# A change to a kernel

A Trainium2 kernel in Tile. Each change is traced through the code before it is run; then its result is given, and at the end why.

## The inputs

From the reference program:

~~~python
D_MODEL = 1024
BATCH = 1
SEQ = 256
DEPTH = 2
N_HEADS = 16
N_KV_HEADS = 4
HEAD_DIM = D_MODEL // N_HEADS
GROUP = N_HEADS // N_KV_HEADS
QKV_DIM = (N_HEADS + 2 * N_KV_HEADS) * HEAD_DIM
ROT_DIM = HEAD_DIM // 4
ROPE_THETA = 500000.0
MOBA_BLOCK = 256
MOBA_TOPK = 3
MOBA_QCHUNK = 16
SWA_WINDOW = 128
D_FF = 3584
N_EXPERTS = 8
TOP_K = 2
PLE_DIM = 256
LN_EPS = 1e-5
N_EVEN = (DEPTH + 1) // 2
N_ODD = DEPTH // 2
kernel_name = "moba_swa_sink_deepnorm_moe_hybrid"
_drawn_inputs = setup_inputs
def setup_inputs(seed: int = 0) -> dict:
    key = jax.random.key(seed)
    ks = jax.random.split(key, 20)
    f32 = jnp.float32
    beta = (8.0 * DEPTH) ** -0.25
    def nrm(k, shape, fan_in, scale=1.0):
        return jax.random.normal(k, shape, f32) * (scale * fan_in ** -0.5)
    x = jax.random.normal(ks[0], (BATCH, SEQ, D_MODEL), f32)
    p = jax.random.normal(ks[1], (DEPTH, BATCH, SEQ, PLE_DIM), f32)
    positions = jnp.broadcast_to(jnp.arange(SEQ, dtype=jnp.int32)[None, :], (BATCH, SEQ))
    w_qkv = nrm(ks[2], (DEPTH, D_MODEL, QKV_DIM), D_MODEL)
    w_o = nrm(ks[3], (DEPTH, N_HEADS * HEAD_DIM, D_MODEL), N_HEADS * HEAD_DIM, beta)
    ln_mix_g = 1.0 + 0.05 * jax.random.normal(ks[4], (DEPTH, D_MODEL), f32)
    ln_mix_b = 0.02 * jax.random.normal(ks[5], (DEPTH, D_MODEL), f32)
    ln_ffn_g = 1.0 + 0.05 * jax.random.normal(ks[6], (DEPTH, D_MODEL), f32)
    ln_ffn_b = 0.02 * jax.random.normal(ks[7], (DEPTH, D_MODEL), f32)
    sinks = 0.5 * jax.random.normal(ks[8], (N_ODD, N_HEADS), f32)
    w_ffn_gate = nrm(ks[9], (N_EVEN, D_MODEL, D_FF), D_MODEL)
    w_ffn_up = nrm(ks[10], (N_EVEN, D_MODEL, D_FF), D_MODEL)
    w_ffn_down = nrm(ks[11], (N_EVEN, D_FF, D_MODEL), D_FF, beta)
    w_router = nrm(ks[12], (N_ODD, D_MODEL, N_EXPERTS), D_MODEL)
    w_exp_gate = nrm(ks[13], (N_ODD, N_EXPERTS, D_MODEL, D_FF), D_MODEL)
    w_exp_up = nrm(ks[14], (N_ODD, N_EXPERTS, D_MODEL, D_FF), D_MODEL)
    w_exp_down = nrm(ks[15], (N_ODD, N_EXPERTS, D_FF, D_MODEL), D_FF, beta)
    w_ple_proj = nrm(ks[16], (DEPTH, PLE_DIM, D_MODEL), PLE_DIM, 0.5)
    w_ple_gate = nrm(ks[17], (DEPTH, D_MODEL, D_MODEL), D_MODEL)
    return {"x": x, "p": p, "positions": positions, "w_qkv": w_qkv, "w_o": w_o,
            "ln_mix_g": ln_mix_g, "ln_mix_b": ln_mix_b, "ln_ffn_g": ln_ffn_g, "ln_ffn_b": ln_ffn_b,
            "sinks": sinks, "w_ffn_gate": w_ffn_gate, "w_ffn_up": w_ffn_up, "w_ffn_down": w_ffn_down,
            "w_router": w_router, "w_exp_gate": w_exp_gate, "w_exp_up": w_exp_up, "w_exp_down": w_exp_down,
            "w_ple_proj": w_ple_proj, "w_ple_gate": w_ple_gate}
def setup_inputs(seed=0):
    import zlib
    import numpy as np
    out = dict(_drawn_inputs(seed))
    spreads = {}
    factors = {'sinks': 8.0}
    for name, (base, spread) in spreads.items():
        noise = np.random.default_rng([zlib.crc32(name.encode()), seed]).standard_normal(out[name].shape)
        drawn = base * np.exp(spread * noise) if base else spread * noise
        out[name] = __import__('jax').numpy.asarray(drawn.astype(out[name].dtype))
    for name, factor in factors.items():
        out[name] = (out[name] * factor).astype(out[name].dtype)
    return out
~~~

## The kernel

This version passes the check below. Parts that the changes do not touch are left out, as marked.

~~~python
import math
from contextlib import ExitStack, contextmanager
import numpy as np
import concourse.bass as bass
import concourse.tile as tile
from concourse import mybir
from concourse._compat import with_exitstack
from concourse.masks import make_identity
F32 = mybir.dt.float32
F32R = mybir.dt.float32r
BF16 = mybir.dt.bfloat16
I32 = mybir.dt.int32
U32 = mybir.dt.uint32
AF = mybir.ActivationFunctionType
ALU = mybir.AluOpType
AX = mybir.AxisListType
PSUM = bass.MemoryType.PSUM
P = 128
D = 1024
S = 256
NT = S // P
KD = D // P
NH, NKV, DH = 16, 4, 64
NQ = NH * DH
NK = NKV * DH
QKV = NQ + 2 * NK
ROT = DH // 4
HALF = ROT // 2
THETA = 500000.0
DFF = 3584
NE = 8
PLE = 256
DEPTH = 2
EPS = 1e-5
ALPHA = (2.0 * DEPTH) ** 0.25
NEG = -1e30
CB = 512
NFC = DFF // CB
C = 128
RAW, HL = 3, 4
PIECE = 1024
Q_PIECE = 512
WO_PIECE = 1024
PM = 2
OWN_FIRST = True
LAZY = True
XLO = "v"
FP = 512
SGC = True
NB = 1
PRE = "vvv"
POST = "gvgv"
LP = 512
LP2 = 512
TF = True
def ENG(nc, e):
    return {"v": nc.vector, "g": nc.gpsimd}[e]
ACT_PT = True
E1_ON = True
@with_exitstack
def trunk(ctx: ExitStack, tc: tile.TileContext, a: dict, out: bass.AP):
    nc = tc.nc
    const = ctx.enter_context(tc.tile_pool(name="const", bufs=1))
    act = ctx.enter_context(tc.tile_pool(name="act", bufs=1))
    wraw = ctx.enter_context(tc.tile_pool(name="wraw", bufs=1))
    whl = ctx.enter_context(tc.tile_pool(name="whl", bufs=1))
    ps = ctx.enter_context(tc.tile_pool(name="ps", bufs=1, space=PSUM))
    def acc_bank(name):
        return ps.tile([P, CB], F32, tag="acc", bufs=4, name=name)
    def gu_bank(name):
        return ps.tile([P, CB], F32, tag="gu", bufs=2, name=name)
    def tr_bank(name):
        return ps.tile([P, CB], F32, tag="tr", bufs=2, name=name)
    def dram(t, offset, ap):
        return bass.AP(tensor=t.tensor, offset=t.offset + offset, ap=ap)
    rings = [(wraw, "raw", RAW, whl, "", HL)]
    turn = {"raw": 0, "hl": 0}
    def ring_slot(kind):
        n = turn[kind]
        turn[kind] += 1
        sizes = [r[:3] if kind == "raw" else r[3:] for r in rings]
        if kind == "hl" and OWN_FIRST:
            sizes.reverse()
        k = n % sum(z[2] for z in sizes)
        for z in sizes:
            if k < z[2]:
                return z
            k -= z[2]
    def own_ring(pool, nraw, nhl):
        rings.append((pool, "xraw", nraw, pool, "x", nhl))
        turn["raw"] = turn["hl"] = 0
    def drop_ring():
        rings.pop()
        turn["raw"] = turn["hl"] = 0
    def w_load(src, row0, nk, width, col0, cols, name, parts=1):
        pool, tag, size = ring_slot("raw")
        raw = pool.tile([P, 2048], F32, tag=tag, bufs=size, name=f"raw_{name}")
        m = nk // parts
        for i in range(parts):
            nc.sync.dma_start(
                raw[:, i * m * cols:(i + 1) * m * cols].rearrange("p (k c) -> p k c", c=cols),
                dram(src, (row0 + i * m * P) * width + col0, [[width, P], [P * width, m], [1, cols]]),
            )
        return raw, nk, cols, name
    def w_parts(loaded, piece):
        raw, nk, cols, name = loaded
        pool, tag, size = ring_slot("hl")
        hi = pool.tile([P, 2048], F32R, tag=tag + "hi", bufs=size, name=f"hi_{name}")
        lo = pool.tile([P, 2048], F32R, tag=tag + "lo", bufs=size, name=f"lo_{name}")
        n = nk * cols
        pieces = [slice(i * piece, (i + 1) * piece) for i in range(n // piece)]
        def high(i):
            cs = pieces[i]
            nc.scalar.activation(hi[:, cs], raw[:, cs], AF.Copy)
        def low(i, on=nc.vector):
            cs = pieces[i]
            on.tensor_tensor(lo[:, cs], raw[:, cs], hi[:, cs].bitcast(F32), op=ALU.subtract)
        return (hi[:, :n].rearrange("p (k c) -> p k c", c=cols),
                lo[:, :n].rearrange("p (k c) -> p k c", c=cols)), high, low
    def w_split(loaded, piece=PIECE, on=None):
        unit, high, low = w_parts(loaded, piece)
        for i in range(loaded[1] * loaded[2] // piece):
            high(i)
            low(i, on or nc.vector)
        return unit
    def w_unit(*args, parts=1, piece=PIECE, on=None):
        return w_split(w_load(*args, parts=parts), piece, on)
    def mm3(o, xh, xl, wh, wl, start, stop):
        nc.tensor.matmul(o, xh, wh, start=start, stop=False)
        nc.tensor.matmul(o, xh, wl, start=False, stop=False)
        nc.tensor.matmul(o, xl, wh, start=False, stop=stop)
    def split_psum(hi, lo, src):
        nc.scalar.activation(hi, src, AF.Copy)
        nc.vector.tensor_tensor(lo, src, hi.bitcast(F32), op=ALU.subtract)
    @contextmanager
    def in_order(engines=("PE", "DVE", "Activation", "Pool")):
        traced = nc.cur_bb.bb.instructions
        start = len(traced)
        yield
        for e in engines:
            last = None
            for ins in traced[start:]:
                if ins.engine == getattr(mybir.EngineType, e):
                    if last is not None:
                        tc.add_manual_dep(ins, last.name, mybir.DependencyInfo(
                            mybir.DependencyClass.NoSync, mybir.DependencyReason.DATA), reason="in_order")
                    last = ins
    x = []
    for t in range(NT):
        xt = act.tile([P, D], F32, tag=f"x{t}", name=f"x_in{t}")
        nc.sync.dma_start(xt, a["x"][0, t * P:(t + 1) * P, :])
        x.append(xt)
    ident = const.tile([P, P], F32, name="ident")
    make_identity(nc, ident)
    identb = const.tile([P, P], BF16, name="identb")
    nc.vector.tensor_copy(identb, ident)
    posi = const.tile([P, NT], I32, name="posi")
    nc.sync.dma_start(posi, a["positions"].rearrange("b (t p) -> p (b t)", p=P))
    m_own = const.tile([P, P], BF16, name="m_own")
    nc.gpsimd.memset(m_own, 0.0)
    nc.gpsimd.affine_select(m_own, m_own, pattern=[[-1, P]], compare_op=ALU.is_ge, fill=NEG,
                            base=0, channel_multiplier=1)
    m_two = []
    for i in range(DEPTH):
        m = const.tile([P, 2, P], BF16, name=f"m_two{i}")
        nc.gpsimd.memset(m, 0.0)
        if i % 2 == 1:
            nc.gpsimd.affine_select(m[:, 0, :], m[:, 0, :], pattern=[[1, P]],
                                    compare_op=ALU.is_gt, fill=NEG, base=0, channel_multiplier=-1)
        nc.gpsimd.affine_select(m[:, 1, :], m[:, 1, :], pattern=[[-1, P]],
                                compare_op=ALU.is_ge, fill=NEG, base=0, channel_multiplier=1)
        m_two.append(m)
    mhalf = const.tile([P, 1], F32, name="mhalf")
    nc.vector.memset(mhalf, -0.5)
    inv = (np.float32(1.0) / np.power(np.float32(THETA), np.arange(0, ROT, 2, dtype=np.float32) / np.float32(ROT))).astype(np.float32)
    invt = const.tile([P, NT, HALF], F32, name="invt")
    for j in range(HALF):
        nc.vector.memset(invt[:, :, j:j + 1], float(inv[j]))
    cosd = const.tile([P, NT, 2, HALF], F32, name="cosd")
    sinn = const.tile([P, NT, 2, HALF], F32, name="sinn")
    def rope_tables():
        posf = const.tile([P, NT], F32, name="posf")
        nc.vector.tensor_copy(posf, posi)
        ang = const.tile([P, NT, HALF], F32, name="ang")
        nc.vector.tensor_tensor(ang, invt, posf[:, :, None].to_broadcast([P, NT, HALF]), op=ALU.mult)
        w = [const.tile([P, NT, HALF], F32, name=f"rw{i}") for i in range(4)]
# ... lines 187 to 189 left out
        def cut(v, bits):
            m, e = math.frexp(v)
            return math.ldexp(math.floor(m * 2.0 ** bits), e - bits)
# ... lines 193 to 213 left out
    rope_tables()
    def transposed(xt, t, name, bank=None):
        hi, lo = x_parts(t, name)
        for h in range(2):
            transpose_half(xt, hi, lo, h, (bank or tr_bank)(f"pt_{name}{t}{h}"))
        return hi, lo
    def x_parts(t, name):
        return [act.tile([P, KD, P], F32R, tag=f"xT{s}", bufs=2, name=f"xT{s}_{name}{t}") for s in "hl"]
    def transpose_half(xt, hi, lo, h, pt):
        for k in range(4):
            nc.tensor.transpose(pt[:, k * P:(k + 1) * P], xt[:, (4 * h + k) * P:(4 * h + k + 1) * P], ident)
        v = pt.rearrange("p (k t) -> p k t", k=4)
        split_psum(hi[:, 4 * h:4 * h + 4, :], lo[:, 4 * h:4 * h + 4, :], v)
    def ln_params(g, b, i):
        lg = act.tile([P, D], F32, tag="lng", name="lng")
        lb = act.tile([P, D], F32, tag="lnb", name="lnb")
        nc.sync.dma_start(lg, dram(g, i * D, [[0, P], [1, D]]))
        nc.sync.dma_start(lb, dram(b, i * D, [[0, P], [1, D]]))
        return lg, lb
    def ln_tiles(t):
        return (act.tile([P, 2, nc.vector.BN_STATS_DIM], F32, tag=f"st{t}", name="st"),
                act.tile([P, 4], F32, tag=f"mv{t}", name="mv"))
    def ln_stats(st, z, c):
        nc.vector.bn_stats(st[:, c, :], z[:, c * CB:(c + 1) * CB])
    def ln_scale(st, mv):
        nc.vector.bn_aggr(mv[:, 0:2], st.rearrange("p a b -> p (a b)"))
        nc.vector.tensor_scalar(mv[:, 2:3], mv[:, 1:2], EPS, None, op0=ALU.add)
        nc.gpsimd.tensor_tensor(mv[:, 3:4], mv[:, 2:3], mhalf, op=ALU.pow)
    def ln_center(z, xo, mv, lg, cs):
        nc.vector.scalar_tensor_tensor(xo[:, cs], z[:, cs], mv[:, 0:1], lg[:, cs], op0=ALU.subtract, op1=ALU.mult)
    def ln_shift(xo, mv, lb, cs):
        nc.vector.scalar_tensor_tensor(xo[:, cs], xo[:, cs], mv[:, 3:4], lb[:, cs], op0=ALU.mult, op1=ALU.add)
    halves = [slice(c * CB, (c + 1) * CB) for c in range(2)]
    def layer_norm(z, lg, lb, xo, t):
        st, mv = ln_tiles(t)
        for c in range(2):
            ln_stats(st, z, c)
        ln_scale(st, mv)
        for cs in halves:
            ln_center(z, xo, mv, lg, cs)
            ln_shift(xo, mv, lb, cs)
    def new_x(t, name):
        return act.tile([P, D], F32, tag=f"x{t}", name=f"{name}{t}")
    def ple_operands(i):
        pv = act.tile([P, NT, 2, P], F32, tag="z0", name=f"p{i}")
        w = act.tile([P, NT, 2, 2, P], F32R, tag="z1", name=f"pT{i}")
        nc.sync.dma_start(pv, a["p"][i, 0].rearrange("(t q) (k c) -> q t k c", t=NT, k=2))
        for t in range(NT):
            pt = tr_bank(f"plt{i}{t}")
            for k in range(2):
                nc.tensor.transpose(pt[:, k * P:(k + 1) * P], pv[:, t, k, :], ident)
            split_psum(w[:, t, 0], w[:, t, 1], pt[:, :2 * P].rearrange("p (k t) -> p k t", k=2))
        return [(w[:, t, 0], w[:, t, 1]) for t in range(NT)]
    def ple_proj(i, pT, unit):
        wh, wl = unit
        pj = {}
        for t in range(NT):
            for c in range(2):
                b = acc_bank(f"pj{i}{t}{c}")
                for k in range(2):
                    cs = slice(c * CB, (c + 1) * CB)
                    mm3(b, pT[t][0][:, k, :], pT[t][1][:, k, :], wh[:, k, cs], wl[:, k, cs], k == 0, k == 1)
                s = act.tile([P, CB], F32, tag=f"pj{t}{c}", name=f"pj{t}{c}")
                nc.scalar.activation(s, b, AF.Copy)
                pj[t, c] = s
        return pj
    def mixer(i, x, xT):
        odd = i % 2 == 1
        with tc.tile_pool(name=f"mix{i}", bufs=1, reuse_waits="tile") as mp:
            lg, lb = ln_params(a["ln_mix_g"], a["ln_mix_b"], i)
            wq, wo = a["w_qkv"], a["w_o"]
            kT = [(mp.tile([P, 2, 2, S], F32R, name=f"kTh{h}"), mp.tile([P, 2, 2, S], F32R, name=f"kTl{h}"))
                  for h in range(2)]
            kz = [mp.tile([P, NKV, 3 * DH], F32, tag=f"kz{t}", name=f"kz{t}") for t in range(NT)]
            v = [mp.tile([P, NK], F32, tag=f"v{t}", name=f"v{t}") for t in range(NT)]
            for t in range(NT):
                nc.gpsimd.memset(kz[t], 0.0)
            if odd:
                sk = mp.tile([P, NH], F32, name="sk")
                nc.sync.dma_start(sk, dram(a["sinks"], (i // 2) * NH, [[0, P], [1, NH]]))
            def q_units(j):
                src = dram(wq, i * D * QKV, [[1, 1]])
                return [w_unit(src, h * 4 * P, 4, QKV, j * CB, CB, f"qkv{i}{j}{h}", piece=Q_PIECE) for h in range(2)]
            def project(j, us, t):
                b = gu_bank(f"qkv{i}{j}{t}")
                for k in range(KD):
                    wh, wl = us[k // 4]
                    mm3(b, xT[t][0][:, k, :], xT[t][1][:, k, :], wh[:, k % 4, :], wl[:, k % 4, :],
                        k == 0, k == KD - 1)
                return b
            def rope(xv, nh, t, name):
                tmp = mp.tile([P, 8, 2, HALF], F32, tag="rtmp", bufs=2, name="rtmp")
                r = xv[:, :, 0:ROT].rearrange("p h (a d) -> p h a d", a=2)
                for s in range(2):
                    nc.vector.tensor_tensor(
                        tmp[:, :nh, s, :], r[:, :, 1 - s, :],
                        sinn[:, t, None, s, :].to_broadcast([P, nh, HALF]), op=ALU.mult)
                for s in range(2):
                    nc.vector.tensor_tensor(
                        r[:, :, s, :], r[:, :, s, :],
                        cosd[:, t, None, s, :].to_broadcast([P, nh, HALF]), op=ALU.mult)
                nc.vector.tensor_tensor(r, r, tmp[:, :nh], op=ALU.add)
            def keys(t, kv):
                nc.vector.tensor_copy(kz[t][:, :, DH:2 * DH], kv[:, 0:NK].rearrange("p (g d) -> p g d", g=NKV))
                nc.scalar.activation(v[t], kv[:, NK:2 * NK], AF.Copy)
                rope(kz[t][:, :, DH:2 * DH], NKV, t, "k")
            def key_parts(h):
                kTh, kTl = kT[h]
                for t in range(NT):
                    pt = tr_bank(f"kt{i}{h}{t}")
                    for gg in range(2):
                        for b in range(2):
                            c0 = DH if b == 0 else 0
                            nc.tensor.transpose(pt[:, (2 * gg + b) * P:(2 * gg + b + 1) * P],
                                                kz[t][:, 2 * h + gg, c0:c0 + P], ident)
                    split_psum(kTh[:, :, :, t * P:(t + 1) * P], kTl[:, :, :, t * P:(t + 1) * P],
                               pt.rearrange("p (g b t) -> p g b t", g=2, b=2))
            aTs, qT, PT = {}, {}, {}
            def queries(h, t, bank):
                q = mp.tile([P, 8, DH], F32, tag="q", bufs=2, name="q")
                nc.scalar.activation(q.rearrange("p h d -> p (h d)"), bank, AF.Copy, scale=DH ** -0.5)
                rope(q, 8, t, "q")
                qTh = mp.tile([P, 4, P], F32R, tag="qTh", bufs=2, name="qTh")
                qTl = mp.tile([P, 4, P], F32R, tag="qTl", bufs=2, name="qTl")
                pt = tr_bank(f"qt{i}{h}{t}")
                for pr in range(4):
                    nc.tensor.transpose(pt[:, pr * P:(pr + 1) * P],
                                        q[:, 2 * pr:2 * pr + 2, :].rearrange("p h d -> p (h d)"), ident)
                split_psum(qTh, qTl, pt.rearrange("p (k t) -> p k t", k=4))
                qT[h, t] = qTh, qTl
            def scores(h, t, bank, pool):
                nkey = (t + 1) * P
                hb = CB // nkey
                qTh, qTl = qT[h, t]
                kTh, kTl = kT[h]
                sb = pool(f"s{i}{h}{t}{bank}")
                mask = m_own if t == 0 else m_two[i].rearrange("p a k -> p (a k)")
                npair = hb // 2
                for pp in range(npair):
                    pr = bank * npair + pp
                    g = pr // 2
                    o = sb[:, pp * 2 * nkey:(pp + 1) * 2 * nkey].rearrange("p (b k) -> p b k", b=2)
                    nc.tensor.matmul(o, qTh[:, pr, :], kTh[:, g, :, 0:nkey], start=pp == 0, stop=False)
                    nc.tensor.matmul(o, qTh[:, pr, :], kTl[:, g, :, 0:nkey], start=False, stop=False)
                    nc.tensor.matmul(o, qTl[:, pr, :], kTh[:, g, :, 0:nkey], start=False, stop=False)
                nc.tensor.matmul(sb, identb, mask[:, None, :].to_broadcast([P, hb, nkey]), start=False, stop=True)
                h0 = h * 8 + bank * hb
                s3 = sb.rearrange("p (h k) -> p h k", h=hb)
                sm = mp.tile([P, 3, 4], F32, tag="sm", bufs=4, name="sm")
                nm, su, rs = sm[:, 0, :hb], sm[:, 1, :hb], sm[:, 2, :hb]
                nc.vector.tensor_reduce(nm, s3, axis=AX.X, op=ALU.max, negate=True)
                if odd:
                    es = mp.tile([P, 4], F32, tag="es", bufs=4, name="es")
                    nc.vector.scalar_tensor_tensor(nm, sk[:, h0:h0 + hb], -1.0, nm, op0=ALU.mult, op1=ALU.min)
                    nc.vector.tensor_tensor(es[:, :hb], sk[:, h0:h0 + hb], nm, op=ALU.add)
                    nc.scalar.activation(es[:, :hb], es[:, :hb], AF.Exp)
                pm = mp.tile([P, CB], F32, tag="pm", bufs=PM, name="pm")
                for hh in range(hb):
                    nc.scalar.activation(pm[:, hh * nkey:(hh + 1) * nkey], s3[:, hh, :], AF.Exp,
                                         bias=nm[:, hh:hh + 1], accum_out=su[:, hh:hh + 1])
                if odd:
                    nc.vector.tensor_tensor(su, su, es[:, :hb], op=ALU.add)
                nc.vector.reciprocal(rs, su)
                for hh in range(hb):
                    nc.vector.tensor_scalar(pm[:, hh * nkey:(hh + 1) * nkey], pm[:, hh * nkey:(hh + 1) * nkey],
                                            rs[:, hh:hh + 1], None, op0=ALU.mult)
                pt = tr_bank(f"pt{i}{h}{t}{bank}")
                for b in range(4):
                    nc.tensor.transpose(pt[:, b * P:(b + 1) * P], pm[:, b * P:(b + 1) * P], ident)
                w = mp.tile([P, 4, P], F32, tag="pT", bufs=4, name="pT")
                (nc.scalar.copy if bank % 2 or ACT_PT else nc.vector.tensor_copy)(w.rearrange("p b t -> p (b t)"), pt)
                PT[h, t, bank] = w
            def values(h, t):
                hb = CB // ((t + 1) * P)
                if h == 0:
                    aTs[t] = [mp.tile([P, KD, P], F32R, name=f"aT{s}{t}") for s in "hl"]
                ob = tr_bank(f"o{i}{h}{t}")
                for pr in range(4):
                    for kt in range(t + 1):
                        for b in range(2):
                            hl = 2 * pr + b
                            bank, hh = hl // hb, hl % hb
                            g = (h * 8 + hl) // 4
                            nc.tensor.matmul(ob[b * DH:(b + 1) * DH, pr * P:(pr + 1) * P],
                                             v[kt][:, g * DH:(g + 1) * DH], PT[h, t, bank][:, hh * (t + 1) + kt, :],
                                             start=kt == 0, stop=kt == t)
                split_psum(aTs[t][0][:, 4 * h:4 * h + 4, :], aTs[t][1][:, 4 * h:4 * h + 4, :],
                           ob.rearrange("p (k t) -> p k t", k=4))
            def attend(h, t, pools):
                n = 2 * (t + 1)
                for bank in range(n):
                    scores(h, t, bank, pools[bank])
                values(h, t)
            warm = mp.tile([P, 1], F32, name="warm")
            nc.scalar.activation(warm, mhalf, AF.Exp)
            kvu, q0u = q_units(2), q_units(0)
            for t in range(NT):
                keys(t, project(2, kvu, t))
            qb = [project(0, q0u, t) for t in range(NT)]
            q1u = q_units(1)
            pp = w_unit(dram(a["w_ple_proj"], i * PLE * D, [[1, 1]]), 0, 2, D, 0, D, f"pp{i}", piece=WO_PIECE)
            src = dram(wo, i * D * D, [[1, 1]])
            us = {(h, c): w_unit(src, h * 4 * P, 4, D, c * CB, CB, f"wo{i}{h}{c}", piece=WO_PIECE)
# ... lines 417 to 420 left out
            key_parts(1)
            pT = ple_operands(i)
            attend(0, 0, [acc_bank] * 2)
            attend(0, 1, [acc_bank] * 4)
            qb = [project(1, q1u, t) for t in range(NT)]
            queries(1, 0, qb[0])
            queries(1, 1, qb[1])
            pj = ple_proj(i, pT, pp)
            attend(1, 0, [gu_bank] * 2)
            attend(1, 1, [gu_bank, gu_bank, acc_bank, acc_bank])
            ob = {}
            for t in range(NT):
                for c in range(2):
                    ob[t, c] = acc_bank(f"ob{i}{t}{c}")
                for h in range(2):
                    for c in range(2):
                        wh, wl = us[h, c]
                        for k in range(4):
                            mm3(ob[t, c], aTs[t][0][:, 4 * h + k, :], aTs[t][1][:, 4 * h + k, :],
                                wh[:, k, :], wl[:, k, :], h == 0 and k == 0, h == 1 and k == 3)
            xo = []
            for t in range(NT):
                z = act.tile([P, D], F32, tag=f"z{t}", name=f"z{t}")
# ... lines 444 to 450 left out
    def buffers(fp):
        return {k: [fp.tile([P, CB], F32, name=f"{k}{n}") for n in range(2)] for k in ("sg", "h")}
    def gate_up(hb, wg, wu, off, f, toks, name, by_token=False, on=None):
        us = {}
        for m, w in (("g", wg), ("u", wu)):
# ... lines 456 to 461 left out
        for m, n in order:
            xh, xl = toks[n]
            b = gu_bank(f"{m}{name}{f}{n}")
            for k in range(KD):
                wh, wl = us[m][k // 4]
                mm3(b, xh[:, k, :], xl[:, k, :], wh[:, k % 4, :], wl[:, k % 4, :], k == 0, k == KD - 1)
            if m == "g":
                sg[n] = hb["sg"][(f + n) % 2]
                nc.scalar.activation(sg[n], b, AF.Silu)
            else:
                hs[n] = hb["h"][(f + n) % 2]
                nc.vector.tensor_tensor(hs[n], b, sg[n], op=ALU.mult)
        return hs
    def h_parts(fp, hv, name, bufs=2):
        pt = tr_bank(f"ht{name}")
        for j in range(4):
            nc.tensor.transpose(pt[:, j * P:(j + 1) * P], hv[:, j * P:(j + 1) * P], ident)
        return h_split(fp, pt, bufs)
    def h_split(fp, pt, bufs):
        hh = fp.tile([P, 4, P], F32R, tag="hTh", bufs=bufs, name="hTh")
        hl = fp.tile([P, 4, P], F32R, tag="hTl", bufs=bufs, name="hTl")
        split_psum(hh, hl, pt.rearrange("p (k t) -> p k t", k=4))
        return hh, hl
    def down_units(wd, off, f, name):
        src = dram(wd, off, [[1, 1]])
        return [w_unit(src, f * CB + h * 2 * P, 2, D, 0, D, f"d{name}{f}{h}") for h in range(2)]
    def down(ob, parts, us, f):
        for k in range(4):
            for c in range(2):
                down_step(ob, parts, us, f, k, c)
    def down_step(ob, parts, us, f, k, c, by_col=False):
        hh, hl = parts
        if by_col:
            wh, wl = (v[:, k, :] for v in us[c])
        else:
            wh, wl = (v[:, k % 2, halves[c]] for v in us[k // 2])
        mm3(ob[c], hh[:, k, :], hl[:, k, :], wh, wl, f == 0 and k == 0, f == NFC - 1 and k == 3)
    def residual(x, ob, t):
        z = act.tile([P, D], F32, tag=f"z{t}", name=f"z{t}")
        for c in range(2):
            cs = slice(c * CB, (c + 1) * CB)
            nc.vector.scalar_tensor_tensor(z[:, cs], x[t][:, cs], ALPHA, ob[c], op0=ALU.mult, op1=ALU.add)
        return z
    def dense_ffn(i, x, xT):
# ... lines 506 to 508 left out
        with tc.tile_pool(name=f"ffn{i}", bufs=1, reuse_waits="tile") as fp:
# ... lines 510 to 513 left out
            for f in range(NFC):
                hs = gate_up(hb, a["w_ffn_gate"], a["w_ffn_up"], off, f, xT, f"f{i}", f in (0, NFC - 1))
                if prev is not None:
                    us = down_units(a["w_ffn_down"], off, f - 1, f"f{i}")
                    for t in range(NT):
# ... lines 519 to 530 left out
    iota1 = const.tile([P, C], F32, name="iota1")
    nc.gpsimd.iota(iota1, pattern=[[1, C]], base=1, channel_multiplier=0, allow_small_or_imprecise_dtypes=True)
    iota8 = const.tile([P, NE], F32, name="iota8")
    nc.gpsimd.iota(iota8, pattern=[[1, NE]], base=0, channel_multiplier=0, allow_small_or_imprecise_dtypes=True)
    before = const.tile([P, P], BF16, name="before")
    nc.gpsimd.memset(before, 1.0)
    nc.gpsimd.affine_select(before, before, pattern=[[1, P]], compare_op=ALU.is_gt, fill=0.0,
                            base=0, channel_multiplier=-1)
    ones = const.tile([P, P], BF16, name="ones")
    nc.gpsimd.memset(ones, 1.0)
    def router_parts(j):
        wr = const.tile([P, KD, NE], F32, name="wr")
        nc.sync.dma_start(wr, a["w_router"][j].rearrange("(k p) e -> p k e", p=P))
        wrh = const.tile([P, KD, NE], F32R, name="wrh")
        wrl = const.tile([P, KD, NE], F32R, name="wrl")
        nc.scalar.activation(wrh, wr, AF.Copy)
        nc.vector.tensor_tensor(wrl, wr, wrh.bitcast(F32), op=ALU.subtract)
        return wrh, wrl
    def route(i, xT, rp, wrh, wrl):
# ... lines 550 to 558 left out
        lT = rp.tile([NE, NT * P], F32, name="lT")
# ... lines 560 to 563 left out
        for t in range(NT):
            lgt = rp.tile([P, NE], F32, name=f"lgt{t}")
            nc.vector.tensor_copy(lgt, pq[:, t * P:t * P + NE])
            mx = rp.tile([P, 8], F32, name=f"mx{t}")
            ix = rp.tile([P, 8], U32, name=f"ix{t}")
            nc.vector.max_with_indices(out_max=mx, out_indices=ix, in_=lgt)
            ixf = rp.tile([P, 2], F32, name=f"ixf{t}")
            nc.vector.tensor_copy(ixf, ix[:, 0:2])
            w = rp.tile([P, 4], F32, name=f"w{t}")
# ... lines 573 to 577 left out
            oh = rp.tile([P, 2, NE], F32, name=f"oh{t}")
            for s in range(2):
                nc.vector.tensor_scalar(oh[:, s, :], iota8, ixf[:, s:s + 1], None, op0=ALU.is_equal)
            sb = rp.tile([P, NE], BF16, name=f"sb{t}")
            nc.vector.tensor_tensor(sb, oh[:, 0, :], oh[:, 1, :], op=ALU.add)
            g = rp.tile([P, NE], F32, name=f"g{t}")
# ... lines 584 to 591 left out
            p1 = rp.tile([P, NE], F32, name=f"p1{t}")
# ... lines 593 to 597 left out
        most = rp.tile([P, 1], F32, name="most")
        nc.vector.tensor_reduce(most, pc[:, :NE], axis=AX.X, op=ALU.max)
        mosti = rp.tile([P, 1], I32, name="mosti")
        nc.vector.tensor_copy(mosti, most)
        return gates, pos1, mosti
    def moe(i, x, xT, router, pj):
        j = i // 2
        y = [act.tile([P, D], F32, tag=f"z{t}", name=f"y{t}") for t in range(NT)]
        with tc.tile_pool(name=f"route{i}", bufs=1, reuse_waits="tile") as rp:
# ... lines 607 to 612 left out
            def first_gate(t):
                b = gu_bank(f"ge00{t}")
                for k in range(KD):
                    wh, wl = us0[k // 4]
                    mm3(b, xT[t][0][:, k, :], xT[t][1][:, k, :], wh[:, k % 4, :], wl[:, k % 4, :], k == 0, k == KD - 1)
                return b
            def h_buffers():
                got = {}
                for t, n in enumerate(("sg", "h")):
                    b = act.tile([P, 2, CB], F32, tag=f"x{t}", name=n)
                    got[n] = [b[:, 0, :], b[:, 1, :]]
                return got
# ... lines 625 to 627 left out
            for t in range(NT):
                hi = rp.tile([P, D], F32R, name=f"xhi{t}")
                lo = rp.tile([P, D], F32R, name=f"xlo{t}")
                nc.scalar.activation(hi, x[t], AF.Copy)
                (nc.vector if XLO == "v" else nc.gpsimd).tensor_tensor(lo, x[t], hi.bitcast(F32), op=ALU.subtract)
                xs.append((hi, lo))
            gb.append(first_gate(1))
# ... lines 635 to 639 left out
            def first_chunk(e0):
                xh, xl, _, pe = e0
                g = acc_bank("sgg")
                for t in range(NT):
                    nc.tensor.matmul(g, pe[t].bitcast(F32), hb["sg"][t], start=t == 0, stop=t == NT - 1)
                nc.scalar.activation(hb["h"][1], g, AF.Copy)
                b = gu_bank("ue00")
                for k in range(KD):
                    wh, wl = first_u[k // 4]
                    mm3(b, xh[:, k, :], xl[:, k, :], wh[:, k % 4, :], wl[:, k % 4, :], k == 0, k == KD - 1)
                nc.vector.tensor_tensor(hb["h"][0], b, hb["h"][1], op=ALU.mult)
                return [hb["h"][0]]
            def gather(fp, e, p1):
                pe = []
                for t in range(NT):
                    q = fp.tile([P, C], F32R, tag=f"pe{t}", bufs=2, name=f"pe{t}")
# ... lines 656 to 658 left out
                for s in range(2):
                    g = act.tile([P, KD, P], F32R, tag=("xTh", "xTl")[s], bufs=2, name=f"xe{s}_{e}")
                    for h in range(2):
# ... lines 662 to 668 left out
                        if s == 0:
                            nc.scalar.activation(dst, pg, AF.Copy)
                        else:
                            nc.vector.tensor_copy(dst, pg)
                    out2.append(g)
# ... lines 674 to 676 left out
                peT = fp.tile([P, NT, P], F32R, tag="peT", bufs=2, name="peT")
                nc.scalar.activation(peT.rearrange("p a b -> p (a b)"), pt[:, :NT * P], AF.Copy)
                return out2[0], out2[1], peT, pe
            def scatter_parts(fp, ob, c):
                oh = fp.tile([P, CB], F32R, tag="oh", bufs=1, name="oh")
                ol = fp.tile([P, CB], F32R, tag="ol", bufs=1, name="ol")
                split_psum(oh, ol, ob[c])
                return oh, ol
            def scatter_mm(sp, peT, parts, t):
                for n, o in enumerate(parts):
                    nc.tensor.matmul(sp, peT[:, t, :], o, start=n == 0, stop=n == 1)
            def scatter_add(sp, e, peT, parts, c, t):
                scatter_mm(sp, peT, parts, t)
                scatter_sum(sp, e, c, t)
            def scatter_sum(sp, e, c, t):
                nc.vector.scalar_tensor_tensor(y[t][:, halves[c]], sp, gates[t][:, e:e + 1], y[t][:, halves[c]],
                                               op0=ALU.mult, op1=ALU.add)
            def scatter(fp, e, ob, peT):
                for c in range(2):
                    parts = scatter_parts(fp, ob, c)
                    for t in range(NT):
                        scatter_add(tr_bank(f"sp{e}{c}{t}"), e, peT, parts, c, t)
            def experts(fp, p1, name, first=None):
# ... lines 700 to 702 left out
                def finish(prev):
                    pe, pf, parts, ob = prev
                    us = down_units(a["w_exp_down"], (j * NE + pe) * D * DFF, pf, f"{name}{pe}")
                    down(ob, parts, us, pf)
                    return (pe, ob) if pf == NFC - 1 else None
                for e in range(NE):
                    xh, xl = got[e][:2]
                    off = (j * NE + e) * D * DFF
                    ob = [acc_bank(f"eo{name}{e}{c}") for c in range(2)]
                    for f in range(NFC):
                        ready = first is not None and e == 0 and f == 0
                        if ready:
                            hs = first(got[0])
                        else:
                            hs = gate_up(hb, a["w_exp_gate"], a["w_exp_up"], off, f, [(xh, xl)], f"{name}{e}",
                                         on=nc.gpsimd if E1_ON and first is not None and e == 0 and f == 1 else None)
                        if pend is not None:
                            scatter(fp, pend[0], pend[1], got[pend[0]][2])
                            pend = None
                        if prev is not None:
                            pend = finish(prev)
                        parts = h_parts(fp, hs[0], f"{name}{e}{f}")
                        prev = (e, f, parts, ob)
                        if f == 3 and e + 1 < NE:
                            got[e + 1] = gather(fp, e + 1, p1)
                if first is not None:
                    return prev[2], prev[3], got[NE - 1][2]
                pend = finish(prev)
                scatter(fp, pend[0], pend[1], got[pend[0]][2])
            def ending(parts, ob, peT, oparts, xo, sig):
                e, f = NE - 1, NFC - 1
                src = dram(a["w_exp_down"], (j * NE + e) * D * DFF, [[1, 1]])
                blocks = [(src, f * CB, 4, D, c * CB, CB, f"dl{c}") for c in range(2)]
                raws = [w_load(*b, parts=n) for b, n in zip(blocks + ple_gate_blocks(i), (1, 2, 1, 1, 1, 1))]
                (st0, mv0), (st1, mv1) = (ln_tiles(t) for t in range(NT))
                xh = [x_parts(t, f"c{i}") for t in range(NT)]
                sp = [[tr_bank(f"sl0{c}") for c in range(2)], [gu_bank(f"sl1{c}") for c in range(2)]]
                pool = nc.gpsimd
                with in_order():
                    turn["hl"] = 1
                    us = [w_split(raws[0])]
                    for k in range(4):
                        down_step(ob, parts, us, f, k, 0, True)
                    turn["hl"] = 0
                    us.append(w_split(raws[1]))
                    pg = [w_parts(r, CB) for r in raws[2:5]]
                    o0 = oparts(ob, 0)
# ... lines 750 to 753 left out
                    for k in range(2):
                        down_step(ob, parts, us, f, k, 1, True)
                    scatter_add(sp[0][0], e, peT, o0, 0, 0)
                    scatter_mm(sp[1][0], peT, o0, 1)
                    low[0](1)
                    for k in range(2, 4):
                        down_step(ob, parts, us, f, k, 1, True)
                    o1 = oparts(ob, 1)
                    ln_stats(st0, y[0], 0)
                    scatter_add(sp[0][1], e, peT, o1, 1, 0)
                    scatter_mm(sp[1][1], peT, o1, 1)
                    ln_stats(st0, y[0], 1)
                    low[0](2, pool)
                    low[0](3, pool)
                    for m in (1, 2):
                        for n in range(4):
                            high[m](n)
                    low[1](0, pool)
                    ln_scale(st0, mv0)
                    for n in range(1, 4):
                        low[1](n, pool)
                    for cs in halves:
                        ln_center(y[0], xo[0], mv0, lg, cs)
# ... lines 777 to 781 left out
                    transpose_half(xo[0], *xh[0], 1, tr_bank("c01"))
                    turn["hl"] = 1
                    pg.append(w_parts(raws[5], CB))
                    units = [p[0] for p in pg]
                    for n in range(4):
                        pg[3][1](n)
                    for n in range(4):
                        low[2](n)
                        pg[3][2](n, pool)
                    for c in range(2):
                        ln_stats(st1, y[1], c)
                    ln_scale(st1, mv1)
                    b = [acc_bank(f"pl{c}") for c in range(2)]
                    gate_mm(b[0], xh[0], units[:2], range(KD))
                    s = gate_sigmoid(b[0], sig(0, 0))
                    gate_mm(b[1], xh[0], units[2:], range(5))
# ... lines 798 to 801 left out
                    for h in range(2):
                        transpose_half(xo[1], *xh[1], h, gu_bank(f"c1{h}"))
                    gate_mm(b[1], xh[0], units[2:], range(5, KD))
                    gate_out(xo, 0, halves[0], s, pj[0, 0], True)
                    gate_out(xo, 0, halves[1], gate_sigmoid(b[1], sig(0, 1)), pj[0, 1], True)
                    ple_token(xo, 1, xh[1], pj, units, sig, True)
                return units
            def finish(us, sig):
                xo = []
                for t in range(NT):
                    xn = new_x(t, "xf")
                    layer_norm(y[t], lg, lb, xn, t)
                    xo.append(xn)
                for t in range(NT):
                    ple_token(xo, t, transposed(xo[t], t, f"c{i}"), pj, us, sig, True)
            lg, lb = ln_params(a["ln_ffn_g"], a["ln_ffn_b"], i)
            with tc.tile_pool(name=f"moe{i}", bufs=1, reuse_waits="tile") as fp:
                def sig(t, c):
                    return fp.tile([P, CB], F32, tag=("oh", "ol")[c], bufs=1, name="sig")
# ... lines 821 to 823 left out
                with tc.If(nc.values_load(most[0:1, 0:1], min_val=0, max_val=S) > C):
                    standing = rings.pop(0)
                    turn["raw"] = turn["hl"] = 0
                    hb = h_buffers()
                    pos2 = []
                    for t in range(NT):
                        q = fp.tile([P, NE], F32, name=f"pos2{t}")
# ... lines 831 to 836 left out
    def ple_gate_blocks(i):
        src = dram(a["w_ple_gate"], i * D * D, [[1, 1]])
        return [(src, h * 4 * P, 4, D, c * CB, CB, f"pg{i}{c}{h}") for c in range(2) for h in range(2)]
    def gate_mm(b, xT, units, ks):
        xh, xl = xT
        for u in range(2):
            steps = [k for k in ks if k // 4 == u]
            wh, wl = units[u]
            for k in steps:
                nc.tensor.matmul(b, xh[:, k, :], wh[:, k % 4, :], start=k == 0, stop=False)
                nc.tensor.matmul(b, xh[:, k, :], wl[:, k % 4, :], start=False, stop=False)
            for k in steps:
                nc.tensor.matmul(b, xl[:, k, :], wh[:, k % 4, :], start=False, stop=k == KD - 1)
    def gate_sigmoid(b, s):
        nc.scalar.activation(s, b, AF.Sigmoid)
        return s
    def gate_out(x, t, cs, s, pj, emit):
        nc.vector.tensor_tensor(s, s, pj, op=ALU.mult)
        nc.vector.tensor_tensor(x[t][:, cs], s, x[t][:, cs], op=ALU.add)
        if emit:
            nc.sync.dma_start(out[0, t * P:(t + 1) * P, cs], x[t][:, cs])
    def ple_token(x, t, xT, pj, us, sig, emit):
        for c in range(2):
            s = sig(t, c)
            parts = 2 if emit and (t, c) == (NT - 1, 1) else 1
            n = CB // parts
            for m in range(parts):
                b = acc_bank(f"pg{t}{c}{m}")[:, :n]
                cs = slice(m * n, (m + 1) * n)
                gate_mm(b, xT, [[w[:, :, cs] for w in u] for u in us[2 * c:2 * c + 2]], range(KD))
                gate_sigmoid(b, s[:, cs])
                gate_out(x, t, slice(c * CB + m * n, c * CB + (m + 1) * n), s[:, cs], pj[t, c][:, cs], emit)
    xT = [transposed(x[t], t, "a") for t in range(NT)]
    for i in range(DEPTH):
# ... lines 871 to 877 left out
        else:
# ... lines 879 to 881 left out
            for t in range(NT):
                ple_token(x, t, xT[t], pj, us, lambda t, c: act.tile([P, CB], F32, tag=f"z{t}", name="sig"), False)
            xT = [transposed(x[t], t, f"d{i}") for t in range(NT)]
_INS = ["x", "p", "positions", "w_qkv", "w_o", "ln_mix_g", "ln_mix_b", "ln_ffn_g", "ln_ffn_b", "sinks",
        "w_ffn_gate", "w_ffn_up", "w_ffn_down", "w_router", "w_exp_gate", "w_exp_up", "w_exp_down",
        "w_ple_proj", "w_ple_gate"]
def kernel(**inputs):
# ... lines 889 to 892 left out
    for name in _INS:
        v = np.ascontiguousarray(inputs[name])
        arrays[f"in_{name}_dram"] = v
        aps[name] = nc.dram_tensor(f"in_{name}_dram", v.shape, mybir.dt.from_np(v.dtype), kind="ExternalInput").ap()
    out = nc.dram_tensor("out_0_dram", (1, S, D), F32, kind="ExternalOutput").ap()
# ... lines 898 to 902 left out
~~~

## The check

Each version is built for the chip and then run in the instruction-level simulator with its race detector on. The run must end, and the outputs must be finite and agree with the reference within bounds. A version can fail by a data race, a semaphore race, a deadlock, NaN or inf, wrong values, a read of memory that it has not written, or a refusal by the build. The simulator fills memory that was never written with NaN and refuses most reads of bytes that still belong to an earlier tile. Tile gives a tile its slot at its first write; tiles of one tag take their slots in the order in which the code first writes them, while other ready work may be reordered; a deadlock over slots is found when the kernel is built.

## Change 1, to the kernel above

~~~diff
--- before.py
+++ after.py
@@ -42,6 +42,8 @@
 Q_PIECE = 512
 WO_PIECE = 1024
 PM = 2
+KEEP = True
+POOL = False
 OWN_FIRST = True
 LAZY = True
 XLO = "v"
@@ -56,7 +58,7 @@
 def ENG(nc, e):
     return {"v": nc.vector, "g": nc.gpsimd}[e]
 ACT_PT = True
-E1_ON = True
+E1_ON = False
 @with_exitstack
 def trunk(ctx: ExitStack, tc: tile.TileContext, a: dict, out: bass.AP):
     nc = tc.nc
@@ -92,15 +94,17 @@
     def drop_ring():
         rings.pop()
         turn["raw"] = turn["hl"] = 0
+    def keep(ins):
+        return tc.keep_in_program_order(ins) if KEEP else ins
     def w_load(src, row0, nk, width, col0, cols, name, parts=1):
         pool, tag, size = ring_slot("raw")
         raw = pool.tile([P, 2048], F32, tag=tag, bufs=size, name=f"raw_{name}")
         m = nk // parts
         for i in range(parts):
-            nc.sync.dma_start(
+            keep(nc.sync.dma_start(
                 raw[:, i * m * cols:(i + 1) * m * cols].rearrange("p (k c) -> p k c", c=cols),
                 dram(src, (row0 + i * m * P) * width + col0, [[width, P], [P * width, m], [1, cols]]),
-            )
+            ))
         return raw, nk, cols, name
     def w_parts(loaded, piece):
         raw, nk, cols, name = loaded
@@ -285,11 +289,11 @@
             kT = [(mp.tile([P, 2, 2, S], F32R, name=f"kTh{h}"), mp.tile([P, 2, 2, S], F32R, name=f"kTl{h}"))
                   for h in range(2)]
             kz = [mp.tile([P, NKV, 3 * DH], F32, tag=f"kz{t}", name=f"kz{t}") for t in range(NT)]
-            v = [mp.tile([P, NK], F32, tag=f"v{t}", name=f"v{t}") for t in range(NT)]
+            v = act.tile([P, NT, NK], F32, tag="z1", name="v")
             for t in range(NT):
                 nc.gpsimd.memset(kz[t], 0.0)
             if odd:
-                sk = mp.tile([P, NH], F32, name="sk")
+                sk = const.tile([P, NH], F32, name="sk")
                 nc.sync.dma_start(sk, dram(a["sinks"], (i // 2) * NH, [[0, P], [1, NH]]))
             def q_units(j):
                 src = dram(wq, i * D * QKV, [[1, 1]])
@@ -315,7 +319,7 @@
                 nc.vector.tensor_tensor(r, r, tmp[:, :nh], op=ALU.add)
             def keys(t, kv):
                 nc.vector.tensor_copy(kz[t][:, :, DH:2 * DH], kv[:, 0:NK].rearrange("p (g d) -> p g d", g=NKV))
-                nc.scalar.activation(v[t], kv[:, NK:2 * NK], AF.Copy)
+                nc.scalar.activation(v[:, t, :], kv[:, NK:2 * NK], AF.Copy)
                 rope(kz[t][:, :, DH:2 * DH], NKV, t, "k")
             def key_parts(h):
                 kTh, kTl = kT[h]
@@ -329,6 +333,9 @@
                     split_psum(kTh[:, :, :, t * P:(t + 1) * P], kTl[:, :, :, t * P:(t + 1) * P],
                                pt.rearrange("p (g b t) -> p g b t", g=2, b=2))
             aTs, qT, PT = {}, {}, {}
+            if not LAZY:
+                for t in range(NT):
+                    aTs[t] = [mp.tile([P, KD, P], F32R, name=f"aT{s}{t}") for s in "hl"]
             def queries(h, t, bank):
                 q = mp.tile([P, 8, DH], F32, tag="q", bufs=2, name="q")
                 nc.scalar.activation(q.rearrange("p h d -> p (h d)"), bank, AF.Copy, scale=DH ** -0.5)
@@ -385,7 +392,7 @@
                 PT[h, t, bank] = w
             def values(h, t):
                 hb = CB // ((t + 1) * P)
-                if h == 0:
+                if LAZY and h == 0:
                     aTs[t] = [mp.tile([P, KD, P], F32R, name=f"aT{s}{t}") for s in "hl"]
                 ob = tr_bank(f"o{i}{h}{t}")
                 for pr in range(4):
@@ -395,7 +402,7 @@
                             bank, hh = hl // hb, hl % hb
                             g = (h * 8 + hl) // 4
                             nc.tensor.matmul(ob[b * DH:(b + 1) * DH, pr * P:(pr + 1) * P],
-                                             v[kt][:, g * DH:(g + 1) * DH], PT[h, t, bank][:, hh * (t + 1) + kt, :],
+                                             v[:, kt, g * DH:(g + 1) * DH], PT[h, t, bank][:, hh * (t + 1) + kt, :],
                                              start=kt == 0, stop=kt == t)
                 split_psum(aTs[t][0][:, 4 * h:4 * h + 4, :], aTs[t][1][:, 4 * h:4 * h + 4, :],
                            ob.rearrange("p (k t) -> p k t", k=4))
@@ -404,7 +411,7 @@
                 for bank in range(n):
                     scores(h, t, bank, pools[bank])
                 values(h, t)
-            warm = mp.tile([P, 1], F32, name="warm")
+            warm = const.tile([P, 1], F32, tag="warm", name="warm")
             nc.scalar.activation(warm, mhalf, AF.Exp)
             kvu, q0u = q_units(2), q_units(0)
             for t in range(NT):
@@ -737,7 +744,7 @@
                 (st0, mv0), (st1, mv1) = (ln_tiles(t) for t in range(NT))
                 xh = [x_parts(t, f"c{i}") for t in range(NT)]
                 sp = [[tr_bank(f"sl0{c}") for c in range(2)], [gu_bank(f"sl1{c}") for c in range(2)]]
-                pool = nc.gpsimd
+                pool = nc.gpsimd if POOL else nc.vector
                 with in_order():
                     turn["hl"] = 1
                     us = [w_split(raws[0])]
~~~

### Trace

1. The diff, hunk by hunk.
 - Constants: `KEEP = True` and `POOL = False` are new. `LAZY` already exists as True.
 - `E1_ON = False`: the `on=` argument to `gate_up` becomes None everywhere.
 - `keep`: wraps each weight DMA of `w_load` in `tc.keep_in_program_order`. The buffers are the raw ring slots.
 - `v`: two tiles in `mp` become one `act` tile [128, 2, 256] F32, tag "z1", which has one buffer.
 - `sk`: moves from `mp` to `const`.
 - `keys`: writes `v[:, t, :]`.
 - `aTs`: an eager branch under `not LAZY`, and `if LAZY and h == 0` in `values`.
 - `values`: reads `v[:, kt, g * DH:(g + 1) * DH]`.
 - `warm`: moves to `const`, tag "warm".
 - `ending`: `pool` becomes `nc.vector`.

2. `E1_ON = False`. The expression `on=nc.gpsimd if E1_ON and ... else None` now yields None. In `w_split`, `low(i, on or nc.vector)` then runs on the Vector engine. The operands are raw, hi and lo in SBUF. Part of `gate_up` is left out, so how it forwards `on` is not seen, but None is already what every other trip passes.

3. `keep`. Under `KEEP`, the result of `nc.sync.dma_start` goes into `tc.keep_in_program_order(ins)`. The return value is dropped at the call site. Neither the Trainium skill nor the printed code describes this method. By its name it constrains the order of weight DMAs on one queue, an order the ring slots already follow, since tiles of one tag are first written in code order. Whether it exists cannot be settled from the printed lines, so no verdict rests on it.

4. `sk` and `warm`. `sk` is [128, 16] F32, 64 bytes per partition, created only in the odd layer, so once. The DMA writes it, and `scores` reads it only under `if odd`, the same condition. `warm` is 4 bytes, created in layer 0 and again in layer 1 on one slot. The second write waits for the release of the first, whose only accessor is the Exp activation before it. No wait can close on itself there.

5. `aTs`. With `LAZY` True the new loop is skipped, and `if LAZY and h == 0` equals the old `if h == 0`. `aTs[t]` is created in `values(0, t)` before `values(1, t)` uses it. Nothing changes.

6. `v`, shape and indices. `v` takes 2 * 256 * 4 = 2048 bytes per partition. The other "z1" tiles are `w` in `ple_operands`, 2*2*2*128*4 = 4096 bytes, and `z{t}` of 1024*4 = 4096 bytes, so the slot is large enough. `keys(t, ...)` writes columns 0..255 of row t, for t = 0 and 1. `values` reads `v[:, kt, g*64:(g+1)*64]` with g from 0 to 3 and kt ≤ t, so every read lands on written bytes. The matmul operand is still 128 partitions by 64 columns in SBUF. Shape is sound.

7. `v`, lifetime. Who else holds "z1" while `v` is live? `keys` writes `v` at the start of the mixer. Its readers are the matmuls of `values(0,0)`, `values(0,1)`, `values(1,0)` and `values(1,1)`. Between the writes and the first reader stands `pT = ple_operands(i)`, which makes `w = act.tile([P, NT, 2, 2, P], F32R, tag="z1", ...)`. The `act` pool has `bufs=1` and this call overrides nothing, so `w` and `v` share one slot. `v` is first written before `w` in code order, so `v` has the slot first. `w` gets it only when `v` is released, after its last accessor, the matmuls of `values(1,1)`.

8. Can `w` simply wait while the attention runs ahead? Other ready work may be reordered, so the test is whether `values(1,1)` can finish without `w`. In `ple_operands`, trip t = 0: `pt = tr_bank("plt00")`, two transposes from `pv` (tag "z0"), then `split_psum(w[:, t, 0], w[:, t, 1], ...)`. The first write of `w` is that split's activation. It stalls on "z1". Trip t = 1 takes `plt01` the same way and its split stalls too.

9. PSUM slots. `tr_bank` has `bufs=2`. In this mixer, tiles of tag "tr" are first written in code order: `kt` banks, those of the left-out lines if any, `plt00`, `plt01`, then `pt0000` from `scores(0,0,0)`. `plt00` and `plt01` occupy both slots. Neither can be released until its split reads it, and each split must write `w`. So `pt0000` has no slot.

10. The chain for layer 0 closes as follows. The transposes into `pt0000` need `plt00` or `plt01` released. That needs `nc.scalar.activation(hi, src, AF.Copy)` into `w`. That needs "z1", held by `v`. Release of `v` needs the matmuls of `values`, the first of which reads `PT[0, 0, 0]`. That tile is copied from `pt0000`. Hence `pt0000` waits for itself.

11. Would a different order of ready work open the cycle? Letting `pt0000` be written before `plt00` would break the code order within the tag, which Tile keeps. A second cycle exists without "tr": `ple_proj` takes four "acc" banks (`pj` for 2 tokens by 2 halves) whose matmuls read `pT`, that is `w`. `attend(1, 1, [gu_bank, gu_bank, acc_bank, acc_bank])` takes "acc" banks after them, with `bufs=4`. Those score banks need a `pj` bank released, which needs `w`, which needs `values(1,1)`, which needs those very scores. So even free "tr" slots would not help. Part of `ple_proj` is named as left out, but its printed matmuls suffice here.

12. Could this show up as a read of stale bytes instead? The release of a tile depends on all its accessors, including reads traced after `w` was created, so `w` is held back and does not overwrite `v`. The outcome is a wait, not a clobber.

13. `ending`, `pool = nc.vector`. The `low[...](n, pool)` subtractions run on the Vector engine, two SBUF inputs and one SBUF output, legal there. `in_order` chains instructions per engine in traced order, and each `low` follows its `high` in the printed lines, as `high[m](n)` precedes `low[1](0, pool)`. Several lines are left out, so only this much can be said. The place is met long after step 10.

14. Ranking. The certain fault is the circular wait over "z1" and "tr" in layer 0's mixer, with a second one over "acc". It holds on every order Tile permits, and slot deadlocks are found while building. The undocumented `tc.keep_in_program_order` leaves a small chance of a different refusal. The forecast is a deadlock reported by the build.

Verdict before the run: it deadlocks (chance of passing: 3 in 100).

### Result

The version deadlocked.

~~~text
DeadlockException: Deadlock detected!
Tile lng_1117 (needed by I-1119, InstDMACopy from kernel.py::234) is waiting for a slot of tag 'lng' (without tag= or offset=, a tile's tag is its name) of pool 'act' (bufs=1); all of that tag's slots are held by lng_184.
Tile lnb_1118 (needed by I-1120, InstDMACopy from kernel.py::235) is waiting for a slot of tag 'lnb' (without tag= or offset=, a tile's tag is its name) of pool 'act' (bufs=1); all of that tag's slots are held by lnb_185.
Tile pT0_490 (needed by I-495, InstActivation from kernel.py::137) is waiting for a slot of tag 'z1' of pool 'act' (bufs=1); all of that tag's slots are held by v_194.
Tile pt0000_522 (needed by I-523, InstMatmult from kernel.py::389) is waiting for a slot of tag 'tr' of pool 'ps' (bufs=2); all of that tag's slots are held by plt00_492, plt01_497.
Tile pm_576 (needed by I-577, InstActivation from kernel.py::379) is waiting for a slot of tag 'pm' (without tag= or offset=, a tile's tag is its name) of pool 'mix0' (bufs=2); all of that tag's slots are held by pm_512, pm_539.
Tile hi_wo011_421 (needed by I-423, InstActivation from kernel.py::118) is waiting for a slot of tag 'hi' of pool 'whl' (bufs=4); all of that tag's slots are held by hi_pp0_389, hi_wo000_397, hi_wo001_405, hi_wo010_413.
If the tiles on a line above must be live at the same time, raise bufs= for their tag or give some of them another tag.
  line 905, in kernel: with tile.TileContext(nc) as tc:
~~~

## Trying a fix

Steps 7 to 10 found it. pT0_490 waits for 'z1', held by v_194; pt0000_522 waits for 'tr', held by plt00_492 and plt01_497. A repair needs v on a slot apart from w: half of 'z0', beside pv, also ends step 11's cycle without enlarging act.

~~~diff
--- before.py
+++ after.py
@@ -259,6 +259,5 @@
     def new_x(t, name):
         return act.tile([P, D], F32, tag=f"x{t}", name=f"{name}{t}")
-    def ple_operands(i):
-        pv = act.tile([P, NT, 2, P], F32, tag="z0", name=f"p{i}")
+    def ple_operands(i, pv):
         w = act.tile([P, NT, 2, 2, P], F32R, tag="z1", name=f"pT{i}")
         nc.sync.dma_start(pv, a["p"][i, 0].rearrange("(t q) (k c) -> q t k c", t=NT, k=2))
@@ -290,5 +289,6 @@
                   for h in range(2)]
             kz = [mp.tile([P, NKV, 3 * DH], F32, tag=f"kz{t}", name=f"kz{t}") for t in range(NT)]
-            v = act.tile([P, NT, NK], F32, tag="z1", name="v")
+            vp = act.tile([P, 2, NT, NK], F32, tag="z0", name=f"vp{i}")
+            v = vp[:, 0, :, :]
             for t in range(NT):
                 nc.gpsimd.memset(kz[t], 0.0)
@@ -427,5 +427,5 @@
                 queries(0, t, qb[t])
             key_parts(1)
-            pT = ple_operands(i)
+            pT = ple_operands(i, vp[:, 1, :, :].rearrange("q t (k c) -> q t k c", k=2))
             attend(0, 0, [acc_bank] * 2)
             attend(0, 1, [acc_bank] * 4)
~~~

The splits can write w on 'z1' while v lives, so both 'tr' banks drain and the projections can finish. The shared tile takes 2 * 2048 = 4096 bytes, exactly the old 'z0' slot, and the residual z0 follows the attention anyway. Remaining risks are the view of pv, a left-out caller, and the small growth of const by sk and warm in the expert layer. These weigh little against a pass. Chance of passing: 86 in 100.

The patched version passed the check.

The run confirms that the build orders the mixer and that the outputs pass; the patched version was not run on a chip. The patch cures the fault: `w` no longer shares a slot with `v`. It gives up `v`'s place on "z1", and "z0" stays held until the attention's last read of `v`, though the residual written there follows anyway. A separate tag for `w` would be another place, at the cost of room in `act`.

## Why change 1 failed

The rule is the check's own: tiles of one tag are first written in code order, and with one buffer the later tile waits for the last use of the earlier one. Such a wait may not stand in front of work which that last use needs. Before the change `v` sat in `mp` under its own tags `v0` and `v1`, so nothing in the attention had to end before `w` could be written.

On a chip. The build stops while the instructions are being ordered, so no program exists and nothing reaches a chip.

The trace in hindsight. Steps 7 to 10 decided it, and the first run reports their chain.

Step 13 is false in "each `low` follows its `high` in the printed lines": no call of `high[0]` is printed before `low[0](1)`, since lines there are left out. It had no bearing. Step 11 is false in "Part of `ple_proj` is named as left out": that function is printed whole, and its argument stands.

The second cycle of step 11 follows from the code, though the message does not list it. The patched version lacks it as well, because `w` no longer waits for `v`.

Step 3's doubt about `tc.keep_in_program_order` is settled: the patched version still makes that call in `w_load` and passes. The sizes in step 6 recount to 2048 and 4096 bytes, though its list of "z1" tiles omits `y1` of `moe`, which is 4096 bytes, and `sig`, which is 2048 bytes. Neither changes the slot's size. Step 3 goes too far in "an order the ring slots already follow": the order within a tag does not hold the next tile's first write behind the second DMA of a load with `parts=2`, and does not cover loads whose rings have different tags.

To carry over. When a tile moves to a single-buffer tag shared with another tile, list every tile of that tag first written between its first write and its last read. If the old tile's readers need anything that cannot happen until such a tile is written, a bank to be freed or a value to be computed, the waits form a cycle.
